# A change to a kernel

A Trainium2 kernel in raw Bass. Each change is traced through the code before it is run; then its result is given, and at the end why.

## The inputs

From the reference program:

~~~python
D_MODEL = 1024
BATCH = 1
SEQ = 512
DEPTH = 2
GRID_W = 64
CTX_LEN = 256
HEAD_DIM = 64
N_Q_HEADS = 8
N_KV_HEADS = 2
GQA_GROUP = N_Q_HEADS // N_KV_HEADS
ATTN_WIDTH = N_Q_HEADS * HEAD_DIM
KV_WIDTH = N_KV_HEADS * HEAD_DIM
CONV_GROUPS = 4
CONV_WIDTH = CONV_GROUPS * 64
CONV_K = 3
FOURIER_GROUPS = 4
FOURIER_GROUP_DIM = 64
FOURIER_WIDTH = FOURIER_GROUPS * FOURIER_GROUP_DIM
N_BRANCHES = 3
D_FF = 4 * D_MODEL
Q_BLOCK = 128
ROPE_THETA = 10000.0
ROPE_HALF = HEAD_DIM // 2
EPS = 1e-6
N_MOD = 6
OFF_B = 0
OFF_C = OFF_B + CONV_WIDTH
OFF_X = OFF_C + CONV_WIDTH
OFF_F = OFF_X + CONV_WIDTH
OFF_Q = OFF_F + FOURIER_WIDTH
OFF_K = OFF_Q + ATTN_WIDTH
OFF_V = OFF_K + KV_WIDTH
OFF_G = OFF_V + KV_WIDTH
IN_WIDTH = OFF_G + N_BRANCHES * D_MODEL
N_EVEN = (DEPTH + 1) // 2
N_ODD = DEPTH // 2
CONF_WIDTH = D_MODEL // 2
CONF_KERNEL = 31
LRU_WIDTH = D_MODEL // 2
LRU_HEADS = 8
LRU_HEAD_DIM = LRU_WIDTH // LRU_HEADS
LRU_CONV = 4
LRU_C = 8.0
AB_OUT = CONF_WIDTH + LRU_WIDTH
def setup_inputs(seed=0):
    out = dict(first_inputs(seed))
    for name, value in second_inputs(seed + 1).items():
        if name != "x":
            out[name + "_2"] = value
    return out
def setup_inputs(seed=0):
    import zlib
    import numpy as np
    out = dict(_drawn_inputs(seed))
    spreads = {}
    factors = {'ctx': 2.874,
     'g_q': 8.0,
     'g_k': 8.0,
     'conf_ln_b_2': 3.896,
     'lru_b_a_2': 22.341,
     'lru_b_x_2': 8.0}
    for name, (base, spread) in spreads.items():
        noise = np.random.default_rng([zlib.crc32(name.encode()), seed]).standard_normal(out[name].shape)
        drawn = base * np.exp(spread * noise) if base else spread * noise
        out[name] = __import__('jax').numpy.asarray(drawn.astype(out[name].dtype))
    for name, factor in factors.items():
        out[name] = (out[name] * factor).astype(out[name].dtype)
    return out
~~~

## The kernel

This version passes the check below. Parts that the changes do not touch are left out, as marked.

~~~python
from contextlib import ExitStack
import numpy as np
import concourse.bass as bass
from concourse import mybir
F32 = mybir.dt.float32
F32R = mybir.dt.float32r
ALU = mybir.AluOpType
ACT = mybir.ActivationFunctionType
AX_X = mybir.AxisListType.X
P = 128
D = 1024
KB = D // P
SEQ = 512
CTX = 256
DEPTH = 2
HEAD = 64
N_HEADS = 8
N_MOD = 6
# ... lines 19 to 27 left out
Z_B, Z_C, Z_X, Z_F, Z_Q, Z_K = 0, 2, 4, 6, 8, 12
# ... lines 29 to 31 left out
MOD_STEPS = tuple((i, k, s) for i in range(N_MOD) for k in range(KB) for s in range(2 if i < 2 else 1))
MOD_AT = tuple(u for u in range(60) for _ in range(2 if u % 16 == 4 else 1))
MOD_BUFFERS = 3
assert len(MOD_STEPS) == len(MOD_AT)
def mod_last(i, k):
    return max(n for n, (a, b, _) in enumerate(MOD_STEPS) if (a, b) == (i, k))
SHIFT = 96
FRONT = (Z_F, Z_F + 1, Z_K, Z_Q, "dft", Z_Q + 1, "mix", Z_Q + 2, Z_Q + 3,
         Z_C, Z_X, Z_B, Z_C + 1, Z_X + 1, Z_B + 1, Z_K + 1)
HEAD_BLOCKS = (Z_K, Z_Q, Z_Q + 1, Z_Q + 2, Z_Q + 3)
M_ORDER = (6, 7, 0, 1, 2, 3, 4, 5)
CONF_WIDTH = 31
QK_ORDER = (0, 4, 1, 5, 2, 6, 3, 7)
WARM, WARM_MIXED, WARM_POST = (4, 2, 8), (0, 2, 11), (2, 2, 11)
PE_TAPS = tuple(range(1, 17))
DVE_TAPS = (0,) + tuple(range(17, CONF_WIDTH))
# ... lines 48 to 53 stand in the diff
def mix_tiles(stream):
    return 2 if stream == "main" else 1
def fill_tiles(layer, stream):
    of, g0, n = HALF_GROUPS[layer, stream]
    out = []
    for i in range(16):
        out.append(("gate", i))
        for g in range(g0 + n * i // 16, g0 + n * (i + 1) // 16):
            out += [("mod", 2 * g), ("mod", 2 * g + 1)]
        if i % 4 == 3:
            out.append(("branch", i // 4))
    return out
def vector_columns():
    cols, at = {}, 0
    for name, n in (
        ("c", 8), ("c_ctx", 8), ("b_mod0", 48), ("b_mod1", 48),
# ... lines 70 to 80 left out
VCOL, N_VCOL = vector_columns()
def plan():
    steps, at = [], 0
    def add(kind, n, layer=0, stream="main"):
# ... lines 85 to 99 left out
    add("mod", FIRST)
# ... lines 101 to 120 left out
def stream_tiles(w):
# ... lines 122 to 146 left out
    def fill(layer, stream):
        w_in, of = w["w_in"][layer], HALF_GROUPS[layer, stream][0]
        for kind, i in fill_tiles(layer, stream):
            if kind == "gate":
                cols(w_in, 14 * P + i % 2 * D + M_ORDER[i // 2] * P, 1)
            elif kind == "mod":
# ... lines 153 to 175 left out
    for kind, layer, stream, at in plan()[0]:
        assert at == len(out), (kind, at, len(out))
        if kind == "mod":
# ... lines 179 to 237 left out
    for i in range(N_MOD):
# ... lines 239 to 241 left out
def vector_table(w):
    t = np.zeros((P, N_VCOL), np.float32)
    def put(name, v):
        at, n = VCOL[name]
# ... lines 246 to 289 left out
class Counts:
    def __init__(self):
        self.n, self.i, self.per, self.at = {}, None, {}, {}
    def now(self, sem, more=0):
        n = self.n.get(id(sem), 0) + more
        if self.i is not None and id(sem) in self.per:
            return self.i * self.per[id(sem)] + n
        assert self.i is None or n - more == self.at.get(id(sem), 0), "a count that changes in a loop"
        return n
    def next(self, sem, n=1):
        self.n[id(sem)] = self.n.get(id(sem), 0) + n
        return self.now(sem)
# ... lines 302 to 310 left out
def build(nc, ws, vecs, mats, ropes, x_in, ctx_in, bv_in, out, upto=None):
# ... lines 312 to 315 left out
    with ExitStack() as stack:
# ... lines 317 to 332 left out
        vec = sb("vec", [P, N_VCOL])
        mat = sb("mat", [P, 4 * P])
        mod = sb("mod", [P, DEPTH, N_MOD * KB, 2])
# ... lines 336 to 355 left out
        banks = stack.enter_context(nc.psum_tensor("bank4", [P, 4, SEQ], F32))
        bank = [banks[:, i, :] for i in range(4)]
# ... lines 358 to 378 left out
        def v(name, i=0):
            return vec[:, VCOL[name][0] + i:VCOL[name][0] + i + 1]
# ... lines 381 to 392 left out
        ss_ready = sem("ss_ready")
        root_ready = sem("root_ready")
# ... lines 395 to 494 left out
        s_mod_read = sem("mod_weights_used")
        s_chunk_sum = sem("mod_products_summed")
# ... lines 497 to 536 left out
        def ctx_shift(k):
            return mod[:, 1, k:k + 1, 1:2].rearrange("p a b -> p (a b)")
# ... lines 539 to 546 left out
        def gate_out(i):
            m, branch = M_ORDER[i // 2], i % 2
            return scr[:, m % 2, :] if branch else z[:, m, :]
        def attn_gate(m):
            return z[:, 12 + m if m < 4 else 4 + m, :]
        class Fill:
            def __init__(self, layer, stream, first, shares):
# ... lines 554 to 561 left out
                for t, (kind, i) in enumerate(self.tiles):
                    if kind != "mod" or i % 2 == 0:
                        self.job.append(len(self.reader))
                        for _ in range(4 if kind == "branch" else 1):
                            job("dve" if kind == "branch" else "act")
# ... lines 567 to 572 left out
                    if kind == "mod" and i % 2:
# ... lines 574 to 576 left out
                cost = {"gate": 8 * 3 * self.T, "branch": 8 * 3 * self.T, "mod": 8 * 256}
# ... lines 578 to 597 left out
        def branch_read(fl, pair_):
            t = fl.tiles.index(("branch", pair_))
            return fl.reader[fl.job[t] + 3][1]
        def rows_read(fl, half):
            t = fl.tiles.index(("mod", 2 * half))
# ... lines 603 to 615 left out
        h_rstd = z[:, 10, :]
        def deferred(kind, layer):
            return 1 if kind == "ml_in" else 2 * layer
        scaled_before = (0, 2, 6)
        def projected(u):
            return scr[:, 0, :] if u == 0 else z[:, QK_ORDER[u - 1], :] if u < 9 else z[:, 15, :]
        def renormed(k):
            return z[:, (8, 9, 11)[k % 3], :]
        def first_raw(u):
            return z[:, 12 + u, :]
        def square_at(k, first, last=None):
            return scr[:, 2 if k == first else 3 if k == last else k % 2, :]
        def mod_weights(tile):
            b = 10 + 2 * (tile % MOD_BUFFERS)
            return z[:, b:b + 2, :].rearrange("p a b -> p (a b)")
# ... lines 631 to 638 stand in the diff
        turn = [None]
        def grouped(eng, n, first, body, C, per=None, size=R):
            turns = n // size
            turn[0] = None
            if first + turns * size + LEAD > n_tiles:
                turns -= 1
            if turns > 1:
                with eng.Fori(0, turns, 1) as i:
                    C.enter(i, per or {})
                    turn[0] = i
                    for u in range(size):
                        body(first + u, u, i * size)
                    C.leave(turns)
                turn[0] = None
            else:
# ... lines 654 to 661 left out
        def _(sp):
            sp.dma_start(vec[:, :], vecs).then_inc(s_vec, 16)
# ... lines 664 to 692 left out
            for t in range(mid, end):
                load(t, ws[t], t - R + 1)
                for tile in range(N_MOD * KB):
# ... lines 696 to 716 left out
        def _(act):
# ... lines 718 to 737 left out
            def root(ps, T, count):
                nc.scalar.activation(scr[:, 2, :T], ps[:, :T], ACT.Sqrt, bias=eps[:, 0:1], scale=1.0 / count)\
                    .then_inc(root_ready, 1)
# ... lines 741 to 749 left out
            def column_roots(T, cols=root_cols):
                n = T // P
                nc.scalar.activation(cols[:, 0:n].rearrange("p (a b) -> p a b", b=1), banks[:, 0:n, 0:1], ACT.Sqrt,
                                     bias=eps[:, 0:1], scale=1.0 / D).then_inc(root_ready, 1)
# ... lines 754 to 772 left out
            def col(name, i, off):
                at0 = VCOL[name][0] + i
                return vec[:, at0:at0 + 1] if isinstance(off, int) else vec[:, bass.ds(off + at0, 1)]
# ... lines 776 to 942 left out
            def row_sent(h):
                if h == 7:
                    act.wait_ge(s_gated, 1)
                act.dma_start(row_of(h), row[0][h:h + 1, :].unsqueeze(1).to_broadcast([1, P, SEQ])).then_inc(s_row_at[h % 2], 16)
# ... lines 947 to 950 left out
            def ml_in(first):
# ... lines 952 to 973 left out
                act.wait_ge(act_own, C.now(act_own) - 1)
# ... lines 975 to 978 left out
                act.wait_ge(act_own, C.now(act_own))
# ... lines 980 to 1005 left out
                act.wait_ge(act_own, C.now(act_own))
            def step(ins):
                ins.then_inc(act_own, 1)
                act.wait_ge(act_own, C.next(act_own))
            def mlstm(first):
                prod0 = C.now(s_prod)
                def upper_part(n):
                    act.wait_ge(s_prod, C.next(s_prod))
                    k = C.now(s_prod) - prod0 - 1
                    if k >= 2:
                        act.wait_ge(s_pv, C.now(s_pv) + k - 1)
                    j = slice(n * P, SEQ)
                    nc.scalar.activation(kv[:, 8 + 2 * (k % 2), j], scr[:, 2 + k % 2, j], ACT.Copy).then_inc(s_prod_hi, 1)
                def numerator_square(h):
                    act.wait_ge(s_pv, C.now(s_pv) + 4 * (h + 1))
# ... lines 1021 to 1023 left out
                def roots(a, b):
                    act.wait_ge(s_total, b)
                    nc.scalar.activation(small[:, 32 + 4 * a:32 + 4 * b], bank[1][:, 4 * a:4 * b], ACT.Sqrt, scale=4.0 / P)\
                        .then_inc(root_ready, 1)
# ... lines 1028 to 1092 left out
            def norm(layer, stream, first, part):
# ... lines 1094 to 1104 left out
                upper(KB, lambda k: scr[:, k % 4, :T], lambda k: h_hi[:, k, :T],
                      lambda k: mod[:, layer, part * KB + k, s:s + 1],
# ... lines 1107 to 1145 left out
            def head_roots(n, T, ss0, rot0=None):
                act.wait_ge(ss_ready, ss0 + n + 1)
                w = 2 * (T // P)
                nc.scalar.activation(head_root(n, w), bank[0][:, 8 * n:8 * n + w], ACT.Sqrt, bias=eps[:, 0:1],
                                     scale=1.0 / HEAD).then_inc(root_ready, 1)
                act.wait_ge(s_head_rstd, C.next(s_head_rstd))
                nc.scalar.activation(scr[:, 0, :w * HEAD].rearrange("p (g d) -> p g d", d=HEAD),
                                     head_rstd(n, w).rearrange("p (g o) -> p g o", o=1).to_broadcast([P, w, HEAD]),
# ... lines 1154 to 1162 left out
            def front(layer, stream, first):
# ... lines 1164 to 1172 left out
                ss0 = C.now(ss_ready)
                rot0 = C.now(s_rot_read) if stream == "main" else None
# ... lines 1175 to 1205 left out
            def attention(layer, stream, first):
# ... lines 1207 to 1209 left out
                pv0, read0 = C.now(s_st), C.now(s_fill_read)
                def fill(i):
                    for t, k in fl.share(i):
# ... lines 1213 to 1226 left out
                        elif kind == "mod" and n % 2:
# ... lines 1228 to 1242 left out
                def exp_kept():
                    act.wait_ge(s_st, C.next(s_st))
                    k = C.now(s_st) - 1
# ... lines 1246 to 1249 left out
                def exp_upper():
                    k = C.now(s_st) - 1
# ... lines 1252 to 1355 left out
            def kv_tail():
                head_roots(0, CTX, C.now(ss_ready))
# ... lines 1358 to 1362 left out
            nc.scalar.activation(c_wide[:, :, 0:2], vec[:, 0:16].rearrange("p (s k) -> p k s", s=2), ACT.Silu)\
                .then_inc(s_silu, 1)
            nc.scalar.activation(c_act[:, :], vec[:, 0:16], ACT.Silu).then_inc(s_silu, 1)
            lam = vec[:, VCOL["lru_lam"][0]:VCOL["lru_lam"][0] + 4]
            step(nc.scalar.activation(small[:, 0:4], lam, ACT.Abs))
            nc.scalar.activation(small[:, 4:8], small[:, 0:4], ACT.Exp, scale=-1.0).then_inc(s_lam, 1)
            for n, (kind, layer, stream, first) in enumerate(steps):
                if kind == "mod":
# ... lines 1371 to 1408 left out
        def _(pe):
# ... lines 1410 to 1446 left out
            def column_norm(first, T, squares_before, spread, with_x):
# ... lines 1448 to 1451 left out
                C.next(root_ready)
# ... lines 1453 to 1456 left out
            def x_spread():
                pe.wait_ge(s_x_rstd, 1)
                for tt in range(SEQ // P):
                    m = nc.tensor.matmul(bank[3][:, tt * P:(tt + 1) * P], first_main[:, tt:tt + 1].to_broadcast([P, P]),
# ... lines 1461 to 1468 left out
            def spread_rstd(T, spread):
                pe.wait_ge(s_rstd, C.next(s_rstd))
                for tt in range(T // P):
                    m = nc.tensor.matmul(spread[:, tt * P:(tt + 1) * P], rstd_cols[:, tt:tt + 1].to_broadcast([P, P]),
# ... lines 1473 to 1476 left out
            def first_mod():
# ... lines 1478 to 1490 left out
                for t in range(FIRST):
# ... lines 1492 to 1501 left out
                    if t == KB + 4:
                        pe.wait_ge(s_bv, 16)
                        part_sums(CTX, 0, 1, True, True).then_inc(ss_ready, 1)
                        C.next(root_ready)
# ... lines 1506 to 1526 left out
            def head_sums(n, T):
# ... lines 1528 to 1533 left out
                C.next(root_ready)
            def head_spread(n, T, qn0):
                pe.wait_ge(s_head_rows, C.next(s_head_rows))
                if n >= 2:
                    pe.wait_ge(s_qn, qn0 + n - 1)
                for tt in range(T // P):
                    t = slice(tt * P, (tt + 1) * P)
                    m = nc.tensor.matmul(bank[1 + n % 2][:, t], scr[:, 0, t], ident, start=True, stop=True)
                m.then_inc(s_rspread, 1)
            def kv_norm1(first):
                k0 = C.now(lo_ready)
                C.next(lo_ready, KB)
                ready(first)
                product(first, CTX, h_hi, h_lo, before=blocks_ready(k0))
                part_sums(SEQ, 2, FF_SQUARES, True, False)
                part_sums(SEQ, 3, 1, False, True).then_inc(ss_ready, 1)
# ... lines 1550 to 1556 stand in the diff
                    m = nc.tensor.matmul(bank[0][:, 2 * tt:2 * tt + 2], ctx_k_square[:, tt * P:(tt + 1) * P],
                                         head_ones[:, 0:P:HEAD], start=True, stop=True)
                m.then_inc(ss_ready, 1)
                C.next(root_ready)
                v_turned("ctx", first + R)
                C.next(lo_ready)
            def front(layer, stream, first):
                T, nf = length(stream), mix_tiles(stream)
                k0, qn0 = C.now(lo_ready), C.now(s_qn) + (1 if layer else 0)
                C.next(lo_ready, KB)
                def z_tile(c, before=None):
                    ready(c)
                    product(c, T, h_hi, h_lo, before=before)
                abreast(first, 2, T, k0)
                if layer:
# ... lines 1572 to 1590 left out
                for parity in range(2):
                    at0 = parity * 2 * nkt
                    c = first + 6 + at0 // per
                    if at0 % per == 0:
                        ready(c)
                    for fb in range(2):
                        for idx in range(2 * nkt):
# ... lines 1598 to 1600 left out
                            m = three(bank[fb][:, parity * half:(parity + 1) * half], y_hi[:, b, a], y_lo[:, b, a],
                                      *w(c, at0 % per + idx, half), idx == 0, idx == 2 * nkt - 1)
# ... lines 1603 to 1625 left out
                pe.wait_ge(s_qn, C.now(s_qn))
                ready(c + 8)
                product(c + 8, T, h_hi, h_lo, o=bank[2][:, :T])
            def attention(layer, stream, first):
# ... lines 1630 to 1636 left out
                e0, e1 = C.now(s_exp), C.now(s_st)
                act0, dve0, score0, max0 = C.now(s_gate_read), C.now(s_fill_read), C.now(s_score), C.now(s_max)
                y_four = C.now(lo_ready)
# ... lines 1640 to 1646 left out
                def fill(i):
                    for t, k in fl.share(i):
# ... lines 1649 to 1655 left out
                        elif kind == "branch":
# ... lines 1657 to 1796 left out
            def w_o(T, first):
                k0 = C.now(lo_ready)
# ... lines 1799 to 1803 left out
            def ff(layer, stream, first):
                T = length(stream)
                k0 = C.now(lo_ready)
                C.next(lo_ready, KB)
                wide = 3 if (layer, stream) == (0, "main") else 2
                def body(c, u, off):
                    if u % 16 == 0:
                        abreast(c, wide, T, k0, off)
                    if u % 16 < wide:
                        return
                    ready(c, off)
                    if u % 16 < KB:
                        product(c, T, h_hi, h_lo)
                    else:
                        def hidden(k):
                            if u % 16 == KB and k > KB - R:
                                pe.wait_ge(post, off + (c - KB + k + 1 + R))
                        product(c, T, y_hi, y_lo, before=hidden)
                if (layer, stream) == (0, "main"):
# ... lines 1823 to 1838 stand in the diff
                k0 = C.now(lo_ready)
                C.next(lo_ready, split_first)
                def body(c, u, off):
                    ready(c, off)
                    product(c, SEQ, a_hi, a_lo, before=blocks_ready(k0) if u == 0 and split_first else None)
                grouped(pe, n, first, body, C)
            def ab(first):
                k0 = C.now(lo_ready)
                C.next(lo_ready, KB)
                def tile(n):
                    ready(first + n)
                    product(first + n, SEQ, h_hi, h_lo)
                abreast(first, 3, SEQ, k0)
                for n in range(3, AB_LRU):
                    tile(n)
# ... lines 1854 to 1907 left out
                for tt in range(4):
                    m = nc.tensor.matmul(bank[2][:, tt * P:(tt + 1) * P], rstd_cols[:, tt:tt + 1].to_broadcast([P, P]),
# ... lines 1910 to 1918 left out
            def last_norm(first, spread):
# ... lines 1920 to 1924 left out
                C.next(root_ready)
# ... lines 1926 to 1928 left out
            def mixed_norm(layer, first):
# ... lines 1930 to 1939 left out
                C.next(root_ready)
                spread_rstd(SEQ, bank[0])
                keep_warm(first, WARM_MIXED[2])
            def four_abreast(first):
                k0 = C.now(lo_ready)
# ... lines 1945 to 1960 left out
            def deferred_spread():
                pe.wait_ge(s_rstd, C.next(s_rstd))
                for tt in range(4):
                    m = nc.tensor.matmul(bank[0][:, tt * P:(tt + 1) * P], rstd_cols[:, tt:tt + 1].to_broadcast([P, P]),
                                         ident, start=True, stop=True)
                m.then_inc(s_h_spread, 1)
            def ml_in(first):
                four_abreast(first)
                part_sums(SEQ, 2, 1, True, True).then_inc(ss_ready, 1)
                C.next(root_ready)
# ... lines 1971 to 1981 left out
            def ffn(layer, first):
                four_abreast(first)
                for u in range(4, FFN_TILES):
# ... lines 1985 to 1987 left out
                    if pos < 2 * n:
                        product(c, SEQ, h_hi, h_lo)
                        if u == 4:
                            part_sums(SEQ, 2, 1, True, True).then_inc(ss_ready, 1)
                            C.next(root_ready)
# ... lines 1993 to 1999 left out
            def mlstm(first):
                pe.wait_ge(post, first - 2 + R)
                gate0, fill0, y0 = C.now(s_gate_read), C.now(s_fill_read), C.now(lo_ready)
# ... lines 2003 to 2062 left out
                def rstd_spread(h):
                    for tt in range(4):
                        m = nc.tensor.matmul(bank[2 * (h % 2)][:, tt * P:(tt + 1) * P],
                                             small[:, 4 * h + tt:4 * h + tt + 1].to_broadcast([P, P]), ident,
                                             start=True, stop=True)
                    m.then_inc(s_rspread, 1)
                st0, p0 = C.now(s_st), C.now(s_p)
# ... lines 2070 to 2108 left out
                C.next(root_ready, 2)
                C.next(s_gate_read, 15)
                C.next(s_fill_read, 8)
                l0, c = C.now(lo_ready), first + 15
# ... lines 2113 to 2130 left out
            for kind, layer, stream, first in steps:
                if kind == "mod":
# ... lines 2133 to 2135 left out
                elif kind == "roots":
                    pe.wait_ge(root_ready, C.now(root_ready))
                    part_sums(length(stream), 2, FF_SQUARES, True, False)
                    part_sums(length(stream), 3, 1, False, True).then_inc(s_ctx_sum, 1)
                    C.next(root_ready)
# ... lines 2141 to 2171 left out
        def _(dve):
            C = Counts()
            def step(ins, sem=dve_own):
                ins.then_inc(sem, 1)
                dve.wait_ge(sem, C.next(sem))
# ... lines 2177 to 2186 left out
            def lower_w(c, off=0):
                t = c + LEAD
                if isinstance(off, int) and t >= n_tiles:
                    return
                u = t % R
                dve.wait_ge(w_hi_ready, off + (t + 1))
                nc.vector.tensor_tensor(w_lo[:, u, :], raw[:, u, :], f(w_hi[:, u, :]), ALU.subtract).then_inc(w_ready, 1)
# ... lines 2194 to 2205 left out
            def norm(layer, stream, part):
                T, src, s = length(stream), x_of(stream), int(stream == "ctx")
                normed_parts(T, src, lambda k: gain[:, layer, part // 3, s, k:k + 1],
                             lambda k: mod[:, layer, part * KB + k, s:s + 1], None if part else first_main if (layer, stream) == (0, "main") else first_roots(stream),
                             None if part or (layer, stream) != (0, "ctx") else first_shift)
            def column_rstd(T, kept=None, between=None):
                if kept is None:
                    dve.wait_ge(root_ready, C.next(root_ready))
# ... lines 2214 to 2216 left out
                else:
                    dve.wait_ge(root_ready, C.now(root_ready))
# ... lines 2219 to 2224 left out
            def first_shift(k):
                if k == 2:
                    first_added(0)
                    dve.sem_inc(s_first_shift, 1)
                    lower_w(FIRST - LEAD)
                if k == 4:
                    lower_w(FIRST - LEAD + 1)
                if k == 7:
                    lower_w(FIRST - LEAD + 2)
            def normed_parts(T, src, gain_of, shift_of=None, kept=None, shift_made=None):
                column_rstd(T, kept)
                rstd = bank[3 if kept is first_main else 0]
                l0 = C.now(lo_ready)
# ... lines 2238 to 2274 left out
            def first_added(i):
                dve.wait_ge(s_first_cols, 2 - i)
                bias = vec[:, VCOL["b_mod0"][0] + i * KB:VCOL["b_mod0"][0] + (i + 1) * KB]
                for c in range(2):
                    step(nc.vector.tensor_tensor(mod[:, 0, i * KB + c:(i + 1) * KB:2, :],
                                                 first_columns(i)[:, c * KB:(c + 1) * KB].rearrange("p (q s) -> p q s", s=2),
                                                 bias[:, c:KB:2].rearrange("p (j o) -> p j o", o=1).to_broadcast([P, 4, 2]),
# ... lines 2282 to 2292 left out
            def gains(layer, half, conditions=2):
                sc, g = (3 * half + 1) * KB, VCOL[f"g{half + 1}_{layer}"][0]
                for s in range(conditions):
                    step(nc.vector.scalar_tensor_tensor(gain[:, layer, half, s, :], mod[:, layer, sc:sc + KB, s],
                                                        1.0, vec[:, g:g + KB], ALU.add, ALU.mult))
            def z_tile(c):
                lower_w(c)
# ... lines 2300 to 2309 left out
            def head_rstds(n, T):
                w = 2 * (T // P)
                dve.wait_ge(root_ready, C.next(root_ready))
# ... lines 2313 to 2319 left out
                    step(nc.vector.tensor_tensor(b, b, z[:, 13, :T], ALU.add), s_rot_read)
                dve.wait_ge(s_rspread, C.next(s_rspread))
                step(nc.vector.tensor_tensor(b, b, bank[1 + n % 2][:, :T], ALU.mult), s_qn)
            def key_parts(stream, block=Z_K):
                T = length(stream)
                c0 = 0 if stream == "main" else SEQ
                cols = slice(c0, c0 + T)
                step(nc.vector.tensor_copy(y_hi[:, 0, :T], z[:, block, :T]))
                step(nc.vector.tensor_tensor(y_lo[:, 0, :T], z[:, block, :T], f(y_hi[:, 0, :T]), ALU.subtract))
                for g in range(2):
                    s = slice(g * HEAD, (g + 1) * HEAD)
                    issue(nc.vector.tensor_copy(k_pair[0:HEAD, g, cols], f(y_hi[s, 0, :T])))
                    issue(nc.vector.tensor_copy(k_one[0:HEAD, g, cols], f(y_hi[s, 0, :T])))
                    step(nc.vector.tensor_copy(k_pair[HEAD:P, g, cols], f(y_lo[s, 0, :T])))
            def kv_norm1(first):
# ... lines 2335 to 2340 stand in the diff
                head_rstds(0, CTX)
                v_lower("ctx")
                head_normed(0, CTX, False, CTX_K)
                key_parts("ctx", CTX_K)
            def front(layer, stream, first):
                T, nf, main = length(stream), mix_tiles(stream), stream == "main"
                for fb in range(2):
                    z_tile(first + fb)
                    early, late = z[:, Z_F + fb, 0:T // 2], z[:, Z_F + fb, T // 2:T]
                    issue(nc.vector.tensor_tensor(z[:, Z_C + fb, 0:T // 2], early, late, ALU.add))
                    step(nc.vector.tensor_tensor(z[:, Z_C + fb, T // 2:T], early, late, ALU.subtract))
                    both(z[:, Z_C + fb, :T], y_hi[:, 2 + fb, :T], y_lo[:, 2 + fb, :T])
                if layer:
                    kv_tail()
                z_tile(first + 2)
                z_tile(first + 3)
                lower_w(first + 4)
# ... lines 2358 to 2363 left out
                for c in range(first + 6, first + 6 + nf):
                    lower_w(c)
# ... lines 2366 to 2377 left out
                head_rstds(1, T)
                head_normed(0, T, main)
                key_parts(stream)
                z_tile(c + 2)
                head_rstds(2, T)
                head_normed(1, T, main)
                z_tile(c + 3)
                head_rstds(3, T)
                head_normed(2, T, main)
                z_tile(c + 4)
                head_rstds(4, T)
                head_normed(3, T, main)
                conv(layer, T, 0)
                z_tile(c + 5)
                head_normed(4, T, main)
# ... lines 2393 to 2400 stand in the diff
                z_tile(c + 8)
            def conv(layer, T, b):
                o, u, wv = z[:, Z_X + b, :T], z[:, Z_C + b, :T], lambda j: v(f"w_conv{layer}", 2 * j + b)
                step(nc.vector.tensor_tensor(u, u, o, ALU.mult))
                step(nc.vector.tensor_scalar(o, u, wv(1), None, ALU.mult))
                step(nc.vector.scalar_tensor_tensor(o[:, 1:T], u[:, 0:T - 1], wv(0), o[:, 1:T], ALU.mult, ALU.add))
                step(nc.vector.scalar_tensor_tensor(o[:, 0:T - 1], u[:, 1:T], wv(2), o[:, 0:T - 1], ALU.mult, ALU.add))
                step(nc.vector.tensor_tensor(o, o, z[:, Z_B + b, :T], ALU.mult))
                both(o, y_hi[:, b, :T], y_lo[:, b, :T])
            q_own = [0]
            def queries(h, T):
                b, s = h // 2, slice(h % 2 * HEAD, (h % 2 + 1) * HEAD)
                nc.vector.tensor_copy(y_hi[s, 6 + h % 2, :T], z[s, Z_Q + b, :T]).then_inc(dve_own, 1)
                q_own[0] = C.next(dve_own)
            def query_parts(h, T):
                b, s = h // 2, slice(h % 2 * HEAD, (h % 2 + 1) * HEAD)
                other, slot = slice(HEAD - h % 2 * HEAD, P - h % 2 * HEAD), 6 + h % 2
                dve.wait_ge(dve_own, q_own[0])
                nc.vector.tensor_copy(y_hi[other, slot, :T], f(y_hi[s, slot, :T])).then_inc(s_q, 1)
                nc.vector.tensor_tensor(y_lo[0:HEAD, slot, :T], z[s, Z_Q + b, :T], f(y_hi[s, slot, :T]),
                                        ALU.subtract).then_inc(s_q, 1)
                C.next(s_q, 2)
            def attention(layer, stream, first):
                T, main = length(stream), stream == "main"
                fl, (pro, per) = fill_of(layer, stream, first), shares(stream)
                step_banks, slots = (2, 1) if main else (1, 2)
                n_kt = KT_ALL if main else CTX // P
                nq = T // P
                gate0, score0 = C.now(s_gate_read), C.now(s_score)
# ... lines 2430 to 2436 stand in the diff
                            if k < 7:
                                dve.wait_ge(s_part, C.next(s_part))
                            else:
                                done(c)
                            dve.wait_ge(s_gate_read, gate0 + gate_read(fl, 4 * n + k // 2))
                            o, ps = gate_out(4 * n + k // 2)[:, :T], fl.bank(job + k // 2)
                            step(nc.vector.scalar_tensor_tensor(o, o, 1.0, ps, ALU.add, ALU.mult),
# ... lines 2444 to 2449 stand in the diff
                    dve.wait_ge(s_mod_cols, C.next(s_mod_cols))
                    b0 = VCOL[f"b_mod{fl.of}"][0] + 2 * half
                    step(nc.vector.tensor_tensor(mod[:, fl.of, 2 * half:2 * half + 2, :],
                                                 fl.bank(job)[:, 0:4].rearrange("p (j s) -> p j s", s=2),
                                                 vec[:, b0:b0 + 2].rearrange("p (j o) -> p j o", o=1)
                                                 .to_broadcast([P, 2, 2]), ALU.add), s_fill_read)
                    if half in (7, 19):
                        gains(fl.of, half // 12)
                def maxima(h, qt):
                    n = C.next(s_score)
                    dve.wait_ge(s_score, n)
                    slot = (n - score0 - 1) % slots
                    view = ring[:, step_banks * slot:step_banks * (slot + 1), :].rearrange("p a b -> p (a b)")
                    nc.vector.reduce_max(mx[:, h % 2, qt:qt + 1], view[:, 0:n_kt * P], AX_X).then_inc(s_max, 1)
                    C.next(s_max)
                def parts():
                    dve.wait_ge(s_exp, C.next(s_exp, 2))
                    k = C.next(s_p)
                    if k > 2:
                        dve.wait_ge(s_pv, k - 2)
                    src, b = z[:, 13 + (k - 1) % 2, :T], 4 + (k - 1) % 2
                    nc.vector.tensor_tensor(y_lo[:, b, :T], src, f(y_hi[:, b, :T]), ALU.subtract).then_inc(s_p, 1)
                def reciprocals(half, parts=(0, 1)):
                    for i in parts:
                        if i == 0:
                            dve.wait_ge(s_on, C.next(s_on, 8))
                        o = scr[:, 2 + half, i * T // 2:(i + 1) * T // 2]
                        step(nc.vector.reciprocal(o, o), s_recip)
                for qt in range(nq):
                    maxima(0, qt)
                    fill(qt)
# ... lines 2481 to 2488 stand in the diff
                    if not main:
                        if h:
                            x_add(h - 1)
                        if more:
                            maxima(h + 1, 0)
                        parts()
                        fill(i)
                        if more:
                            maxima(h + 1, 1)
                        if h + 2 < N_HEADS:
                            queries(h + 2, T)
                            query_parts(h + 2, T)
                        fill(i + 1)
                        fill(i + 2)
                        if h == 5:
# ... lines 2504 to 2517 left out
                    if h + 2 < N_HEADS:
                        queries(h + 2, T)
                        query_parts(h + 2, T)
# ... lines 2521 to 2533 left out
            def merge(stream, first):
# ... lines 2535 to 2544 left out
                    g, ps = attn_gate(m)[:, :T], bank[m // 2] if m % 2 else ring[:, at_tile % R, :]
                    step(nc.vector.scalar_tensor_tensor(g, g, 1.0, ps[:, :T], ALU.add, ALU.mult))
                    issue(nc.vector.tensor_tensor(z[:, m, :T], z[:, m, :T], g, ALU.add), t_ready)
                def low(m):
                    dve.wait_ge(hi_ready, C.next(hi_ready))
                    issue(nc.vector.scalar_tensor_tensor(h_lo[:, m, :T], z[:, m, :T], 0.5, f(h_hi[:, m, :T]), ALU.mult,
                                                         ALU.subtract), lo_ready)
                z_tile(first)
                z_tile(first + 1)
                lower(4, lambda k: z[:, Z_Q + k, :T], lambda k: y_lo[:, 4 + k, :T], lambda k: y_hi[:, 4 + k, :T],
                      before=normed)
                dve.sem_inc(s_free, 1)
                for m in range(2, KB):
                    z_tile(first + m)
# ... lines 2559 to 2571 stand in the diff
                g = part * KB + m
                g = mod[:, layer, g, s:s + 1] if isinstance(m_off, int) else \
                    mod[:, layer, bass.ds(m_off + g, 1), s:s + 1].rearrange("p o n -> p (o n)")
                o = at(xs[:, :, :T], m, m_off)
                step(nc.vector.scalar_tensor_tensor(o, ring[:, c % R, :T], g, o, ALU.mult, ALU.add), post)
                return o
            def w_o(layer, stream, first):
                T = length(stream)
                for u in range(KB):
                    lower_w(first + u)
                    if u < KB - 1:
                        add_squares(residual(first + u, u, 0, 0, layer, stream, 2), T, start=u == 0)
# ... lines 2584 to 2589 stand in the diff
                    for n in range(len(MOD_STEPS)):
                        if MOD_AT[n] == u:
                            i, k, s = MOD_STEPS[n]
                            tile = i * KB + k
                            if s == 0:
                                dve.wait_ge(s_mod_in[tile % MOD_BUFFERS], 16 * (tile // MOD_BUFFERS + 1))
                            o, c_col = mod_products(i, s), c_act[:, s * KB + k:s * KB + k + 1]
                            if k == 0:
                                ins = nc.vector.tensor_scalar(o, mod_weights(tile), c_col, None, ALU.mult)
                            else:
                                dve.wait_ge(s_mod_read, n - 1 if i < 2 else n)
# ... lines 2601 to 2607 stand in the diff
                        nc.vector.reciprocal(rstd_cols[:, :CTX // P], first_roots("ctx")[:, :CTX // P]).then_inc(s_rstd, 1)
                        C.next(s_rstd)
                    if u == 56:
                        dve.wait_ge(s_rspread, C.next(s_rspread))
                    blocks, lows = CTX_BLOCKS.get(u, ()), CTX_LOWS.get(u, ())
                    for n in range(2):
                        for k in blocks[n:n + 1]:
                            ctx_block(k)
                        for k in lows[n:n + 1]:
                            ctx_low(k)
                def ctx_block(k):
                    if k >= 4:
                        dve.wait_ge(lo_ready, C.now(lo_ready))
                    issue(nc.vector.scalar_tensor_tensor(ctx_normed(k), xc[:, k, :], gain[:, 1, 0, 1, k:k + 1],
                                                         bank[0][:, :CTX], ALU.mult, ALU.mult), t_ready)
                def ctx_low(k):
# ... lines 2624 to 2637 stand in the diff
                    if between:
                        between()
                    if m < KB:
                        dve.wait_ge(evac, C.next(evac))
                        step(nc.vector.tensor_tensor(z[:, m % 2, :T], scr[:, m % 2, :T], scr[:, m % 2, :T], ALU.mult))
                        step(nc.vector.tensor_copy(y_hi[:, m, :T], z[:, m % 2, :T]))
                        step(nc.vector.tensor_tensor(y_lo[:, m, :T], z[:, m % 2, :T], f(y_hi[:, m, :T]),
                                                ALU.subtract), post)
                    else:
                        if m == 2 * KB - 1:
                            squares_done()
                        o = residual(c, m - KB, off, 0, layer, stream, 5)
                        if m == 2 * KB - 1:
                            last_squares(o, T)
                        else:
# ... lines 2653 to 2658 left out
            def post_norm(gain_of):
# ... lines 2660 to 2667 left out
                dve.wait_ge(s_x, C.now(s_x))
            def mix_out(layer, first):
                for u in range(KB):
                    if layer or u:
                        lower_w(first + u)
# ... lines 2673 to 2679 left out
            def passed(n, first):
                def body(c, u, off):
                    lower_w(c, off)
# ... lines 2683 to 2685 left out
            def ab(first):
                def lower_tile(n):
                    lower_w(first + n)
# ... lines 2689 to 2848 left out
            def residual_parts(i, first, mixed, gain):
                column_rstd(SEQ, between=lambda: lower_w(first))
                for k in range(KB + 2):
# ... lines 2852 to 2868 left out
                    if k == KB:
                        lower_w(first + 1)
                dve.wait_ge(s_h_sum, 7 * (i + 1))
                squares_done()
            def ffn(layer, first):
                i = deferred("ffn", layer)
                residual_parts(i, first, f"post_mix{layer}", f"pre_ffn{layer}")
                for u in range(2, 5):
                    lower_w(first + u)
                dve.wait_ge(root_ready, C.next(root_ready))
                nc.vector.reciprocal(rstd_cols[:, :], root_cols[:, :]).then_inc(s_rstd, 1)
                C.next(s_rstd)
                lower_w(first + 5)
                lower_w(first + 6)
# ... lines 2883 to 2896 left out
                for u in range(4, FFN_TILES):
                    c = first + u
                    pos, n = (u % 24, 8) if u < 48 else (u - 48, 6)
                    if u > 6:
                        lower_w(c)
# ... lines 2902 to 2934 left out
            def ml_in(first):
                i = deferred("ml_in", 1)
                residual_parts(i, first, "post_ffn0", "pre_mix1")
                for u in range(2, 5):
                    lower_w(first + u)
                dve.wait_ge(root_ready, C.next(root_ready))
# ... lines 2941 to 2947 left out
                l0 = C.now(lo_ready)
# ... lines 2949 to 2963 left out
                lower_w(first + 5)
# ... lines 2965 to 2971 left out
                lower_w(first + 6)
# ... lines 2973 to 2977 left out
                lower_w(first + 7)
# ... lines 2979 to 2991 left out
                lower_w(first + 8)
# ... lines 2993 to 3004 left out
            def mlstm(first):
                prod0 = C.now(s_prod)
# ... lines 3007 to 3038 left out
                def fill(h, n):
                    if h == 7 and n > 1:
                        return
                    if n % 2 == 0:
                        lower_w(first + 2 * h + n // 2)
                    if n == 3:
                        v_lower(h + 1)
                def rstds(a, b):
                    dve.wait_ge(root_ready, C.next(root_ready))
# ... lines 3048 to 3055 left out
                p0, gate0 = C.now(s_p), C.now(s_gate_read)
                weights(0, 0)
                lower_w(first - 1)
# ... lines 3059 to 3107 left out
            lam = vec[:, VCOL["lru_lam"][0]:VCOL["lru_lam"][0] + 4]
# ... lines 3109 to 3121 left out
            step(nc.vector.tensor_scalar(o_bias[:, :], vec[:, VCOL["ml_b"][0] + 8:VCOL["ml_b"][0] + 16], 0.5, None, ALU.mult))
            for o, name, n in ((half_b, "ab_b", 8), (half_ba, "lru_ba", 4), (half_bx, "lru_bx", 4)):
                step(nc.vector.tensor_scalar(o[:, :], vec[:, VCOL[name][0]:VCOL[name][0] + n], 0.5, None, ALU.mult))
# ... lines 3125 to 3129 left out
            for g in range(2):
                step(nc.vector.tensor_tensor(head_pick[:, g * HEAD:(g + 1) * HEAD],
                                             ident[:, 32 * g:32 * g + 1].to_broadcast([P, HEAD]),
                                             ident[:, HEAD + 32 * g:HEAD + 32 * g + 1].to_broadcast([P, HEAD]), ALU.add))
            for kind, layer, stream, first in steps:
                if kind == "mod":
                    xc_square_sum()
                    first_added(1)
                    gains(0, 0)
                elif kind == "norm1" and (layer, stream) == (0, "ctx"):
                    dve.wait_ge(root_ready, C.next(root_ready))
                    norm(0, "ctx", 0)
                    step(nc.vector.tensor_copy(v_bias[:, :], bias_columns))
                elif kind == "roots":
                    C.next(root_ready)
# ... lines 3145 to 3195 left out
~~~

## The check

Each version is built for the chip and then run in the instruction-level simulator with its race detector on. The run must end, and the outputs must be finite and agree with the reference within bounds. A version can fail by a data race, a semaphore race, a deadlock, NaN or inf, wrong values, a read of memory that it has not written, or a refusal by the build. The simulator fills memory that was never written with NaN and refuses most reads of bytes that still belong to an earlier tile.

## Change 1, to the kernel above

~~~diff
--- before.py
+++ after.py
@@ -48,6 +48,7 @@
 PAD = 16
 POOL_ADDS = 5
 FF_SQUARES = 7
+LATE_SUMS = 4
 FIRST_WARM = (1, 1, 1, 2, 6)
 AB_GATE_TILE = (5, 7, 10, 12)
 AB_LRU, AB_GELU, AB_TAPS, AB_TILES = 8, 13, 17, 25
@@ -631,8 +632,9 @@
         def mod_products(i, s):
             b = 2 + 2 * (2 * (i % 2) + s)
             return z[:, b:b + 2, :].rearrange("p a b -> p (a b)")
-        def mod_sums(i):
-            return bank[2 + i % 2][:, 0:2 * KB].rearrange("p (j s) -> p j s", s=2)
+        def mod_sums(i, late=0):
+            at0 = 16 * late
+            return bank[2 + i % 2][:, at0:at0 + 2 * KB].rearrange("p (j s) -> p j s", s=2)
         def summed_after(u):
             return [i for i in range(N_MOD) if u == MOD_AT[mod_last(i, KB - 1)] + 2]
         ff_main = next(at0 for kind, layer, stream, at0 in steps if (kind, layer, stream) == ("ff", 0, "main"))
@@ -1550,7 +1552,10 @@
                 C.next(root_ready)
                 ready(first + 1)
                 product(first + 1, CTX, h_hi, h_lo)
+                pe.wait_ge(root_ready, C.now(root_ready))
+                mod_sum(LATE_SUMS, 1)
                 spread_rstd(SEQ, bank[0])
+                mod_sum(LATE_SUMS + 1, 1)
             def kv_tail(first):
                 pe.wait_ge(sq_ready, C.next(sq_ready))
                 for tt in range(CTX // P):
@@ -1823,16 +1828,17 @@
                     for u in range(64):
                         body(first + u, u, 0)
                         for i in summed_after(u):
-                            mod_sum(i)
+                            if i < LATE_SUMS:
+                                mod_sum(i)
                         if u == 52:
                             spread_rstd(CTX, bank[0])
                 else:
                     grouped(pe, 64, first, body, C, size=16)
-            def mod_sum(i):
+            def mod_sum(i, late=0):
                 pe.wait_ge(s_mod_read, mod_last(i, KB - 1) + 1)
                 for j in range(KB):
                     for s in range(2 if i < 2 else 1):
-                        m = nc.tensor.matmul(mod_sums(i)[:, j, s:s + 1], mod_products(i, s)[:, j * P:(j + 1) * P],
+                        m = nc.tensor.matmul(mod_sums(i, late)[:, j, s:s + 1], mod_products(i, s)[:, j * P:(j + 1) * P],
                                              ones[:, 0:1], start=True, stop=True)
                 m.then_inc(s_chunk_sum, 1)
             def plain(n, first, a_hi, a_lo, split_first=KB):
@@ -2335,6 +2341,8 @@
                 lower_w(first)
                 normed_parts(SEQ, x, lambda k: gain[:, 1, 0, 0, k:k + 1], lambda k: mod[:, 1, k:k + 1, 0:1].rearrange("p a b -> p (a b)"))
                 dve.wait_ge(evac, C.next(evac))
+                for i in range(LATE_SUMS, N_MOD):
+                    mod_added(i, 1)
                 posted()
                 z_tile(first + 1)
             def kv_tail():
@@ -2393,8 +2401,9 @@
                 z_tile(c + 6)
                 step(nc.vector.memset(scr[:, 2:4, :], 1.0))
                 step(nc.vector.memset(f(y_lo[HEAD:SHIFT, 6:8, :T]), 0.0))
-                queries(0, T)
-                query_parts(0, T)
+                for h in range(2):
+                    queries(h, T)
+                    query_parts(h, T)
                 z_tile(c + 7)
                 conv(layer, T, 1)
                 dve.sem_inc(s_free, 1)
@@ -2430,7 +2439,7 @@
                 def fill(i):
                     for t, k in fl.share(i):
                         (kind, n), c, job = fl.tiles[t], first + t, fl.job[t]
-                        if k == 0:
+                        if k == 0 and kind != "branch":
                             lower_w(c)
                         if kind == "branch" and k % 2:
                             m, branch = M_ORDER[2 * n + k // 4], k // 2 % 2
@@ -2444,6 +2453,8 @@
                                  dve_own if branch else s_fill_read)
                             if branch:
                                 step(nc.vector.tensor_tensor(z[:, m, :T], z[:, m, :T], o, ALU.add), s_fill_read)
+                            if k == 7:
+                                lower_w(c)
                         if k == 7 and t in fl.columns:
                             columns(*fl.columns[t])
                 def columns(half, job):
@@ -2481,8 +2492,6 @@
                     if qt == 0:
                         v_lower(stream)
                 fill(nq)
-                queries(1, T)
-                query_parts(1, T)
                 parts()
                 for h in range(N_HEADS):
                     more, i = h + 1 < N_HEADS, pro + per * h
@@ -2559,13 +2568,13 @@
                 for m in range(KB + 1):
                     if m < KB:
                         c = first + KB + m // 2
-                        if m % 2 == 0:
-                            lower_w(c)
                         sum_of(m, c)
                         if m % 2:
                             posted()
                     if m:
                         low(m - 1)
+                    if m < KB and m % 2:
+                        lower_w(c)
             def residual(c, m, off, m_off, layer, stream, part):
                 T, xs, s = length(stream), x_of(stream), int(stream == "ctx")
                 done(c, off)
@@ -2584,6 +2593,14 @@
                     else:
                         squares_done()
                         last_squares(residual(first + u, u, 0, 0, layer, stream, 2), T)
+            def mod_added(i, late=0):
+                dve.wait_ge(s_chunk_sum, i + 1)
+                b0, n = VCOL["b_mod1"][0] + i * KB, 2 if i < 2 else 1
+                step(nc.vector.tensor_tensor(mod[:, 1, i * KB:(i + 1) * KB, 0:n], mod_sums(i, late)[:, :, 0:n],
+                                             vec[:, b0:b0 + KB].rearrange("p (j o) -> p j o", o=1)
+                                             .to_broadcast([P, KB, n]), ALU.add))
+                if i in (1, 4):
+                    gains(1, i // 3, n)
             def ff(layer, stream, first):
                 T = length(stream)
                 def mod_step(u):
@@ -2601,7 +2618,7 @@
                                 ins = nc.vector.scalar_tensor_tensor(o, mod_weights(tile), c_col, o, ALU.mult, ALU.add)
                             ins.then_inc(s_mod_read, 1)
                     for i in range(N_MOD):
-                        if u - 1 in [a for a in range(64) if i in summed_after(a)]:
+                        if i < LATE_SUMS and u - 1 in [a for a in range(64) if i in summed_after(a)]:
                             mod_added(i)
                     if u == 50:
                         dve.wait_ge(root_ready, C.now(root_ready))
@@ -2624,14 +2641,6 @@
                     dve.wait_ge(hi_ready, C.next(hi_ready))
                     issue(nc.vector.scalar_tensor_tensor(h_lo[:, k, :CTX], ctx_normed(k), ctx_shift(k), f(h_hi[:, k, :CTX]),
                                                          ALU.add, ALU.subtract), lo_ready)
-                def mod_added(i):
-                    dve.wait_ge(s_chunk_sum, i + 1)
-                    b0, n = VCOL["b_mod1"][0] + i * KB, 2 if i < 2 else 1
-                    step(nc.vector.tensor_tensor(mod[:, 1, i * KB:(i + 1) * KB, 0:n], mod_sums(i)[:, :, 0:n],
-                                                 vec[:, b0:b0 + KB].rearrange("p (j o) -> p j o", o=1)
-                                                 .to_broadcast([P, KB, n]), ALU.add))
-                    if i in (1, 4):
-                        gains(1, i // 3, n)
                 def body(c, u, off, between=None):
                     m = u % 16
                     lower_w(c, off)
~~~

### Trace

1. Hunks in order.
- `LATE_SUMS = 4`: a constant.
- `mod_sums(i, late)`: columns 0..15 or 16..31 of `bank[2 + i % 2]`.
- PE `kv_norm1`: a wait on `root_ready`, then `mod_sum(4, 1)`, the spread into bank 0, and `mod_sum(5, 1)`.
- PE `ff`: only sums 0..3 stay, and `mod_sum` gains `late`.
- DVE `kv_norm1`: `mod_added(4, 1)` and `mod_added(5, 1)` after the `evac` wait.
- DVE `front`: `queries`/`query_parts` for heads 0 and 1, touching y_hi and y_lo slots 6 and 7, `dve_own`, `s_q`.
- DVE `fill`: `lower_w` of a branch tile moves from k = 0 to k = 7.
- DVE attention: the head 1 query calls are removed.
- DVE `merge`: `lower_w` moves to odd m, after `low`.
- `mod_added` moves out of `ff` to the DVE scope, and `ff` calls it for i < 4 only.

2. Late sums, counts. `MOD_STEPS` has 16 + 16 + 4·8 = 64 entries. `mod_last(4, 7)` = 55 and `mod_last(5, 7)` = 63, so the PE waits are 56 and 64 on `s_mod_read`. `MOD_AT[55]` is 52 and `MOD_AT[63]` is 59, so the DVE issues those products inside `ff`. `s_chunk_sum` still rises in order 1..6; the DVE waits for 5 and 6 in `mod_added`. Both match.

3. Can the new wait hang? PE: `part_sums(SEQ, 3, 1, False, True).then_inc(ss_ready, 1)`, `C.next(root_ready)`, the product of `first + 1`, then `pe.wait_ge(root_ready, C.now(root_ready))`. The root needs `ss_ready`, already issued. The later spread already needs `s_rstd`, which the DVE makes from that root. The new wait asks for nothing later than the old chain did.

4. PSUM. `column_roots` reads `banks[:, 0:n, 0:1]`, with n = 4 for SEQ, so ACT touches column 0 of banks 2 and 3. Does PE collide with that read? The wait for `root_ready` is met on completion of the activation, so PE writes bank 2 afterwards. The Trainium skill says `first_mm` clears bits over the whole bank and quadrant, not data; the column sums ended with stop and are already read, and no accumulation is open there.
The DVE reads bank 2 after `s_chunk_sum` 5 while PE may write bank 0 or bank 3. It reads bank 3 only after `s_chunk_sum` 6. `normed_parts` reads bank 0 here (`kept` is None), and `mod_sum(5, 1)` writes bank 3. These are different banks.

5. Does a later PE write reach bank 2 or 3 before the DVE reads? PE goes on to `front`, whose `abreast` and products go to the ring; the tail of the context keys waits for `sq_ready`, which the DVE raises in `kv_tail` after `kv_norm1`. The printed `mix` writes banks 0 and 1. The bodies of `abreast` and `v_turned` are left out; the latter follows the `sq_ready` wait. No printed line overwrites the sums early.

6. Do the product operands survive? `mod_products(4, 0)` gives b = 2, z blocks 2 and 3; `mod_products(5, 0)` gives b = 6, blocks 6 and 7. Formerly block pair 2..3 was read after u = 54, now in `kv_norm1`. In `ff` the printed z writes are `z[:, m % 2, :]` (0 and 1), the mod weights (10..15) and the products themselves; no i = 6 reuses either pair. `ctx_normed(k)` and `CTX_K` are left out. `if k >= 4: dve.wait_ge(lo_ready, ...)` suggests four rotating places of 256 columns, whose address is not printed. That stays open.
Next `front` writes `Z_F` (6 and 7) only on evacuation of products that PE issues after `mod_sum(5, 1)`. The Trainium skill states that matmuls complete in program order, so the sums have finished reading by then.

7. Who reads `mod[:, 1, 32:48]` and `gain[:, 1, 1]` before the late write? `kv_norm1` uses parts 0 and `gain[:, 1, 0]`. Parts 4 and 5 serve the second half of layer 1, later on the same DVE. `mod_added` uses `step`, which waits on its own completion; `gains(1, 1, 1)` also steps. For n = 1 only column s = 0 is written by PE and only `[:, :, 0:1]` is read, so no unwritten PSUM is read. The operand has one PSUM tensor input and one SBUF input, as before.

8. Scope. `kv_norm1` names `mod_sum` and `mod_added`, defined later in the same engine functions; both calls run after all definitions. The names resolve.

9. Early head 1 queries. `queries(1)` reads `z[64:128, Z_Q]`, the same block as head 0, finished by `head_normed` well before. It writes y_hi slot 7 and `y_lo[0:64, 7]`. Is slot 7 still in use? The memset just above already writes `y_lo[HEAD:SHIFT, 6:8]`, so y_lo slot 7 is treated as free there. For y_hi, keys use 0, convolution 0 and 1, Fourier input 2 and 3, probability parts 4 and 5. The DFT reads of `y_hi[:, b, a]` precede the banks' evacuation and this point. Slots 6 and 7 have the same history: last used, if at all, by those DFT reads. `conv(layer, T, 1)`, issued afterwards, writes only block 1. No clobber.

10. `s_q` values. Each head adds 2 from the DVE in order; heads 0 and 1 now give 4 before attention, and head 2 gives 6 as before. A wait for 2 is met by head 0's pair only, since the DVE queue is FIFO and the increments come from one engine. `q_own[0]` is refreshed before each `query_parts`. The reuse of slot 6 by head 2 keeps its place in the loop.

11. Branch `lower_w`. For branch tile c the lowering of c + LEAD now follows the k = 7 step, inside `if kind == "branch" and k % 2`. k = 7 is odd, so it runs exactly once, and before `lower_w(c + 1)` at the next tile; the `w_ready` order holds. Can it deadlock? The steps at k = 1, 3, 5 wait on `s_part`, k = 7 on `done(c)`; both come from PE tile c, whose weights came from `lower_w(c - LEAD)`. The gate waits concern earlier gate tiles. PE needs c + LEAD only after c. A branch split over two shares puts other DVE waits in between; PE's matching order is left out, yet those waits would have to sit behind tile c + LEAD in the PE stream, which needs the rest of c and the following tiles to fit one share. A small risk.

12. Merge. m = 0: sum; m = 1: sum, `posted()`, `low(0)`, `lower_w(first + 8)`. m = 3, 5, 7 lower first + 9, + 10, + 11. m = 8: only `low(7)`. Four lowerings, in order. `low(m - 1)` waits `hi_ready`, which ACT raises after `t_ready` from a sum already issued. PE tile first + 9 needs at latest `lower_w(first + 6)`, issued before `sum_of(2)` waits for it. No cycle.

13. Weighing. No printed line shows a fault. The riskiest new access is PE's late read of z blocks 2..3 and 6..7 in `kv_norm1`; the printed writers avoid them, and the `s_mod_read` waits and PE order close the rest, with the address of `ctx_normed` and `CTX_K` unseen. The late PSUM write is closed by `pe.wait_ge(root_ready, C.now(root_ready))`. The forecast is a pass, with a race on those z blocks as the main alternative.

Verdict before the run: it passes the check (chance of passing: 74 in 100).

### Result

The version passed the check.

## Why change 1 passed

A near version failed with a data race:

~~~text
PsumBankConflict: PSUM bank conflict (core 0): PE WRITE(bank4) and the earlier Activation READ(bank4) both use PSUM bank 2, partitions 0-31, and nothing orders them: the earlier instruction is Activation instruction #768 and engine PE is only synchronized with Activation instructions through #765.
Prior Instruction I-2191 : ACT Activation wait:S[ss_ready]>=14 out=[dt.float32@small_set+48:[[64, 128], [1, 4]]] in=[dt.float32@bank4_set:[[2048, 128], [512, 4]], dt.float32@eps_set:[[1, 128], [1, 1]], 0.0009765625, 0] func=ActivationFunctionType.Sqrt  update:S[root_ready]++1
[cut]
~~~

From that version to this one:

~~~diff
--- before.py
+++ after.py
@@ -1553,4 +1553,5 @@
                 ready(first + 1)
                 product(first + 1, CTX, h_hi, h_lo)
+                pe.wait_ge(root_ready, C.now(root_ready))
                 mod_sum(LATE_SUMS, 1)
                 spread_rstd(SEQ, bank[0])
~~~

The easiest place to break is the first late sum in PE `kv_norm1`. ACT's `column_roots` reads `banks[:, 0:n, 0:1]`. With T = SEQ, n is 4, so one Sqrt reads column 0 of all four banks. `mod_sum(LATE_SUMS, 1)` writes `bank[2 + 4 % 2]`, bank 2, from column 16. The columns differ, but the bank and partitions are shared. The Trainium skill's PSUM page says two engines on one bank and 32-partition quadrant collide even at disjoint columns.

The wait on `s_mod_read` orders PE with DVE products issued in `ff`, before this Sqrt. The near version had no wait for this Sqrt in front of the write. Its message names a PE write to bank 2 against a Sqrt with input `[[2048, 128], [512, 4]]`, scale 0.0009765625 = 1/1024, and `root_ready` update. PE was synchronized with ACT only through #765, and the read was #768. The one differing line, `pe.wait_ge(root_ready, C.now(root_ready))`, waits for that activation's own increment.

`mod_sum(LATE_SUMS + 1, 1)`, on bank 3, comes after `spread_rstd`, whose `s_rstd` wait already follows `root_ready` through the DVE. So only the first late sum needed the added line.

The trace in hindsight. The forecast was right. Step 4 decided it: it found the four-bank read by ACT and closed it with the `root_ready` wait that the near version lacks. Step 13 ranked the z blocks as the riskiest access, yet named this wait for the PSUM write.

Two statements in step 5 are false, though its conclusion held. It said that the DVE raises `sq_ready` in `kv_tail`. The printed DVE `kv_tail` opens with `head_rstds(0, CTX)`, which waits for a root that needs PE's `ss_ready`, and PE raises that only after its `sq_ready` wait; so `sq_ready` must be raised elsewhere, in lines not printed. It also said that the products of `front` go to the ring, but the last one has `o=bank[2][:, :T]`, and `head_spread` writes bank 2 too, through `bank[1 + n % 2]` at odd n. Both come later in PE's stream. The body of `abreast` is not printed. Step 6 left `ctx_normed` and `CTX_K` open, step 9's history of slots 6 and 7 was an inference, and step 11 left a small deadlock risk. The pass settles these for the simulator; no chip run is shown.

To carry over. When a PE write is moved next to a norm whose Sqrt reads one column from several PSUM banks, list every bank that read covers and find a wait on its completion before the write; disjoint columns do not separate the two engines.
